# A change to a kernel

A Trainium2 kernel in raw Bass. Each change is traced through the code before it is run; then its result is given, and at the end why.

## The inputs

From the reference program:

~~~python
D_MODEL = 1024
BATCH = 1
SEQ = 128
DEPTH = 2
DEC_BATCH = 1
DEC_SEQ = 256
PAST_LEN = 128
GRID_W = 64
N_EVEN = (DEPTH + 1) // 2
N_ODD = DEPTH // 2
CONV_DIM = 512
CONV_K = 3
POOL_WINDOWS = (2, 4, 8, 16)
N_POOL = 4
POOL_DIM = 512
POOL_GROUP = POOL_DIM // N_POOL
EVEN_IN = 3 * CONV_DIM + POOL_DIM
EVEN_MIX = CONV_DIM + POOL_DIM
N_HEADS = 8
QK_NOPE = 128
QK_ROPE = 64
QK_HEAD = QK_NOPE + QK_ROPE
V_DIM = 128
Q_RANK = 384
KV_RANK = 256
ROPE_THETA = 10000.0
Q_BLOCK = 128
FNET_GROUPS = 4
FNET_GROUP_DIM = 64
FNET_DIM = FNET_GROUPS * FNET_GROUP_DIM
ODD_IN = Q_RANK + KV_RANK + QK_ROPE + FNET_DIM
ODD_MIX = N_HEADS * V_DIM + FNET_DIM
D_FF = 2816
N_EXPERTS = 8
TOP_K = 2
D_FF_EXPERT = 1792
ALPHA = (2 * DEPTH) ** 0.25
BETA = (8 * DEPTH) ** -0.25
LN_EPS = 1e-5
RMS_EPS = 1e-6
kernel_name = "hybrid_diffusion_prefix_trunk_step"
~~~

The reference program's inputs, by name, type and shape:

~~~text
x_prompt: float32 [1, 128, 1024]
x_sample: float32 [1, 256, 1024]
cache_ckv: float32 [1, 1, 128, 256]
cache_kpe: float32 [1, 1, 128, 64]
c: float32 [1, 1024]
c_ctx: float32 [1024]
ada_w: float32 [2, 1024, 6144]
ada_b: float32 [2, 6144]
ln_g: float32 [2, 2, 1024]
ln_b: float32 [2, 2, 1024]
ev_w_in: float32 [1, 1024, 2048]
ev_conv_w: float32 [1, 3, 512]
ev_pool_w: float32 [1, 4, 128, 128]
ev_pool_scale: float32 [1, 512]
ev_w_out: float32 [1, 1024, 1024]
ffn_w_gate: float32 [1, 1024, 2816]
ffn_w_up: float32 [1, 1024, 2816]
ffn_w_down: float32 [1, 2816, 1024]
od_w_in: float32 [1, 1024, 960]
od_q_norm: float32 [1, 384]
od_kv_norm: float32 [1, 256]
od_w_q_b: float32 [1, 384, 1536]
od_w_kv_b: float32 [1, 256, 2048]
od_fnet_w: float32 [1, 256, 256]
od_w_out: float32 [1, 1280, 1024]
moe_router: float32 [1, 1024, 8]
moe_w_gate: float32 [1, 8, 1024, 1792]
moe_w_up: float32 [1, 8, 1024, 1792]
moe_w_down: float32 [1, 8, 1792, 1024]
~~~

## The kernel

This version passes the check below. Parts that the changes do not touch are left out, as marked.

~~~python
from contextlib import ExitStack
import numpy as np
import concourse.bass as bass
from concourse import mybir
F32 = mybir.dt.float32
F32R = mybir.dt.float32r
I32 = mybir.dt.int32
ALU = mybir.AluOpType
ACT = mybir.ActivationFunctionType
AX = mybir.AxisListType
P = 128
D = 1024
KD = D // P
SEQ, DEC, PAST = 128, 256, 128
TOK = SEQ + DEC
NG = TOK // P
# ... lines 17 to 28 left out
NE = 8
# ... lines 30 to 36 left out
NPANEL = 6 * D // PANEL
UCOL = 256
UNITS_FF = FF // UCOL
UNITS_E = FFE // UCOL
CODES = 3 * NE
# ... lines 42 to 44 left out
    at, out = 0, {}
# ... lines 46 to 49 left out
def base_constants():
    n = np.arange(P)
    row = lambda v: np.tile(np.asarray(v, np.float32)[None, :], (P, 1))
    cand = [(e, r) for e in range(NE) for r in (1, 2)]
    return columns([
# ... lines 55 to 58 left out
        ("expert", row(np.tile(np.arange(NE), NG))),
        ("item", row(np.arange(TABLE))),
        ("cand_code", row([e + NE * r for e, r in cand])),
        ("cand_expert", row([e for e, _ in cand])),
        ("base", row([j if j < NE else 0 for j in range(TABLE)])),
# ... lines 64 to 88 left out
def pool_counts():
    out = np.zeros((NPOOL, TOK), np.float32)
    for w, win in enumerate(WINDOWS):
        at = 0
# ... lines 93 to 103 left out
        n, at = self.n, self.n % RING
# ... lines 105 to 110 left out
class Ring:
    def __init__(self):
        self.landed, self.used, self.units = [0] * 4, [0] * 4, {}
    def unit(self, name, slot, dmas):
        before = self.used[slot]
        self.landed[slot] += 16 * dmas
        self.used[slot] += 1
# ... lines 118 to 125 left out
def plan():
    r = Ring()
    for p in range(NPANEL):
        r.unit(("ada", p), p % 4, 1)
# ... lines 130 to 133 left out
    for n, at in ((8, 2), (9, 3), (10, 1), (11, 2)):
        r.unit(("ada", n), at, 1)
    before_ff = list(r.used)
    for name, at in ((("ada", 12), 1), (("odin", 0), 2), (("odin", 1), 3), (("ada", 13), 0)):
        r.unit(name, at, 1)
    pair = (list(r.landed), list(r.used))
    for i in range(NH // 2):
        r.unit(("pair", i), 3, PAIR_DMAS)
    for name, at in ((("odout", 0), 1), (("odout", 1), 2), (("ada", 15), 3), (("ada", 14), 1)):
# ... lines 143 to 149 left out
def build(nc, x_prompt, x_sample, cache_ckv, cache_kpe, c, c_ctx, ada_w, ada_b, ln_g, ln_b, ev_w_in, ev_conv_w,
          ev_pool_w, ev_pool_scale, ev_w_out, ffn_w_gate, ffn_w_up, ffn_w_down, od_w_in, od_q_norm, od_kv_norm,
          od_w_q_b, od_w_kv_b, od_fnet_w, od_w_out, moe_router, moe_w_gate, moe_w_up, moe_w_down,
          base_rows, odd_rows, dft_rows, pool_inv, y_prompt, y_sample, new_ckv, new_kpe):
    ctx = ExitStack()
    with ctx:
        def sb(name, shape, dt=F32):
            return ctx.enter_context(nc.sbuf_tensor("sb_" + name, shape, dt))
        def sem(name):
            return ctx.enter_context(nc.semaphore(name))
        gate_rows = nc.dram_tensor("gate_rows", (DEPTH, 4, D), F32, kind="Internal").ap()
        WR = sb("ring", [P, 4, SLOT])
# ... lines 162 to 164 left out
        AS = nc.alloc_sbuf_tensor_at("sb_split_acts", [P, SLOT], F32R, offset=ring_at + 12 * SLOT)
        X = sb("x", [P, NG, D])
        HT = sb("ht", [P, KD, TOK])
        GB = sb("gate_rows", [P, 2, D])
        LG = sb("ln_gain", [P, D])
        LB = sb("ln_bias", [P, D])
        T = sb("temp", [P, D])
        CST = sb("constants", [P, BASE_ROWS.shape[1]])
        MT = sb("mod_cols", [P, DEPTH, 6 * KD, 2])
        ROWS = sb("rows", [NROWS, P])
        BROWS = sb("mod_bias_rows", [DEPTH * 6 * KD, P])
        COLS = sb("cols", [P, NROWS])
        BCOLS = sb("mod_bias", [P, DEPTH * 6 * KD])
# ... lines 178 to 183 stand in the diff
        scratch_at = nc.sbuf_base - 4 * SCRATCH
        PS = ctx.enter_context(nc.psum_tensor("ps", [P, 8, 512], F32))
        def cst(name, rows=P):
            at, n = BASE[name]
            return CST[0:rows, at:at + n]
        ident = cst("ident")
        def carve(*parts):
            at, out = 0, []
            for n in parts:
                out.append(SCR[:, at:at + n])
                at += n
            assert at <= SCRATCH, at
            return out
        ZW, UW = SEQ + DEC + 4, SEQ + DEC + 32
        UX, UB, Z, UP, ICNT, SA, SBB, CV, MIX, PW = carve(
            4 * TOK, 4 * TOK, 4 * ZW, 4 * UW, 4 * TOK, UW, UW, ZW, 8 * TOK, 4 * P)
# ... lines 200 to 205 left out
        SIL, HF = carve(TOK, TOK)
        HFS = nc.alloc_sbuf_tensor_at("sb_split_hidden", [P, 2, 2, TOK], F32R, offset=scratch_at + 4 * 1024)
        HX = AS[:, :].rearrange("p (s k n) -> p s k n", s=2, k=KD)
        (U, KDUP, CK, QHT, CKT, KPT, OC, FNW, GT, AT) = carve(
            NG * ODD_IN, 4 * P, KVR, 3 * TOK, 2 * 512, 512, ODD_ROWS.shape[1], 2 * FD, 2 * TOK, 4992)
        DC = AT[:, 2304:2304 + DFT_ROWS.shape[1]]
        KVN = AT[:, 3600:3600 + KVR]
        U, KDUP, QHT, CKT, FNW, GT = (r4(a, n) for a, n in ((U, NG), (KDUP, 4), (QHT, 3), (CKT, 2), (FNW, 2), (GT, 2)))
        FA = r4(AT[:, 0:2 * 768], 2)
        FT = r4(AT[:, 1536:1536 + 2 * TOK], 2)
        cut = np.cumsum([0, 2 * TOK, TOK, 256, 1024, 1024, 2 * TOK, 2 * TOK])
        QN, QP, RT, KT, VV, PB, PTB = (AT[:, int(a):int(b)] for a, b in zip(cut[:-1], cut[1:]))
# ... lines 218 to 225 stand in the diff
        YS = AS[:, 2 * D + 2 * UCOL:4 * D + 2 * UCOL].rearrange("p (s n) -> p s n", s=2)
        PT = AS[:, 4 * D + 2 * UCOL:4 * D + 2 * UCOL + TOK]
        landed = [sem(f"landed{s}") for s in range(4)]
        used = [sem(f"used{s}") for s in range(4)]
        names = """cst_in rows_in x_in stored lnp_in pw_in icnt_in oddc_in cache_in kvn_in
            fnw_in rout_in out_done kv_out rows_t cols_ready sc_ready mm_a mm_b st_a st_b cols_t cols_done mt_ready
            xt_t ht_a ht_d u_ps u_act u_dve z_pad mix_conv pp_ready pm_ps mix_pool y_ps var_ready sd_ready ln_x
            g_ps up_ps sil ff_h odi_ps odu ssq odn kd_ready odt_ps odt_a rot_ps kpt_ready f1_ps fa f2_ps ft
            f3_ps gt pj_ps pj_a pj_d qrot_ps qp_ready s_ps nmax e_done p_ready pt_ps pt_ready o_ps o_ready
            lg_ps hkt_ps hk d_ready ex_ready m_ready pos_ps tab_ready pos_ready
            gu_ps esil eh t_ps yd ysb y_lo x_last pg_ready ptt_ps pt_sb cb_ps cb_done mp_ready disp_ps xe_done
            gates_t gates_out x_full hi_done lo_done w_used hx_hi hx_lo fh_hi fh_lo xe_hi eht_hi eht_lo
            dve_chain act_chain pool_chain""".split()
        s = {n: sem(n) for n in names}
        (cst_in, rows_in, x_in, stored, lnp_in, pw_in, icnt_in, oddc_in, cache_in, kvn_in,
         fnw_in, rout_in, out_done, kv_out, rows_t, cols_ready, sc_ready, mm_a, mm_b, st_a, st_b, cols_t, cols_done, mt_ready,
         xt_t, ht_a, ht_d, u_ps, u_act, u_dve, z_pad, mix_conv, pp_ready, pm_ps, mix_pool, y_ps, var_ready, sd_ready,
         ln_x, g_ps, up_ps, sil, ff_h, odi_ps, odu, ssq, odn, kd_ready, odt_ps, odt_a, rot_ps, kpt_ready,
         f1_ps, fa, f2_ps, ft, f3_ps, gt, pj_ps, pj_a, pj_d, qrot_ps, qp_ready, s_ps, nmax, e_done, p_ready, pt_ps,
         pt_ready, o_ps, o_ready, lg_ps, hkt_ps, hk, d_ready, ex_ready, m_ready, pos_ps, tab_ready, pos_ready,
         gu_ps, esil, eh, t_ps, yd, ysb, y_lo, x_last, pg_ready, ptt_ps, pt_sb, cb_ps, cb_done, mp_ready, disp_ps,
         xe_done, gates_t, gates_out, x_full, hi_done, lo_done, w_used, hx_hi, hx_lo, fh_hi, fh_lo, xe_hi, eht_hi, eht_lo,
         dve_chain, act_chain, pool_chain) = (s[n] for n in names)
        raw_in = [sem(f"raw_in{r}") for r in range(RING)]
        ring, ring_before_ff, pair_base = plan()
# ... lines 251 to 270 left out
        MIXER_PANELS = -(-2 * D // PANEL)
        COMBOS = [(h, qt) for h in range(2) for qt in range(NG)]
        NC6 = len(COMBOS)
# ... lines 274 to 280 left out
        def more_items(eng):
            eng.wait_ge(tab_ready, 1)
            return eng.value_load(TAB[0:1, 0:1], min_val=NE - 1, max_val=TABLE - 4)
# ... lines 284 to 286 left out
        def _(sp):
            def free(name):
                sl, _, before = ring.units[name]
                if before:
                    sp.wait_ge(used[sl], before)
# ... lines 292 to 302 left out
            def gate_up_piece(piece, gate, up, more=0):
# ... lines 304 to 306 left out
                sp.dma_start(dst[:, :, 0:UCOL], gate).then_inc(raw_in[at], 16)
                sp.dma_start(dst[:, :, UCOL:2 * UCOL], up).then_inc(raw_in[at], 16)
# ... lines 309 to 316 left out
            def ff_gate_up(piece, u, c):
                cols = bass.ds(u * UCOL, UCOL)
                gate_up_piece(piece, fg[:, 2 * c:2 * c + 2, cols], fu[:, 2 * c:2 * c + 2, cols], more=int(c == 0))
            def ff_down(piece, u, b):
                down_piece(piece, fd[:, bass.ds(u, 1), b, :])
            def moe_gate_up(piece, e, u, c, more=0):
                one, rows, cols = bass.ds(e, 1), slice(2 * c * P, (2 * c + 2) * P), slice(u * UCOL, (u + 1) * UCOL)
                gate_up_piece(piece, moe_w_gate[0, one, rows, cols].rearrange("e (k p) n -> p (e k) n", p=P),
                              moe_w_up[0, one, rows, cols].rearrange("e (k p) n -> p (e k) n", p=P), more)
# ... lines 326 to 336 left out
            def ada(n):
                l, p = divmod(n, NPANEL)
                load(("ada", n), ada_w[l, :, p * PANEL:(p + 1) * PANEL])
            sp.dma_start(CST[:, :], base_rows).then_inc(cst_in, 16)
            sp.wait_ge(rows_in, 128)
            for n in range(NPANEL):
                ada(n)
# ... lines 344 to 350 left out
            for n in (8, 9):
                ada(n)
            sp.wait_ge(used[0], ring_before_ff[0])
            for c in range(4):
                ff_gate_up(FF_FIRST[c], 0, c)
            for n in (10, 11):
                ada(n)
# ... lines 358 to 366 left out
            ada(12)
            for t in range(2):
                load(("odin", t), od_w_in[0, :, t * 480:(t + 1) * 480])
            ada(13)
            qb = od_w_q_b[0].rearrange("(k p) (h c) -> p k h c", p=P, h=NH)
            kvb = od_w_kv_b[0].rearrange("(k p) (h c) -> p k h c", p=P, h=NH)
            with sp.Fori(0, NH // 2) as i:
                sp.wait_ge(used[3], i + pair_base[1][3])
# ... lines 375 to 387 left out
            sp.wait_ge(used[0], ring.used[0])
            for c in range(4):
                moe_gate_up(E_FIRST[c], 0, 0, c)
            ada(15)
            ada(14)
            moe_item(0, 0, 1)
            more = more_items(sp)
            with sp.Fori(0, more) as j:
                e = sp.value_load(TAB[0:1, bass.ds(j + 2 + TABLE, 1)], min_val=0, max_val=NE - 1)
                e_next = sp.value_load(TAB[0:1, bass.ds(j + 3 + TABLE, 1)], min_val=0, max_val=NE - 1)
# ... lines 398 to 403 left out
            sp.wait_ge(kv_out, 32)
        @block.gpsimd
        def _(pool):
# ... lines 407 to 421 left out
            def gain_bias(done):
                pool.wait_ge(lnp_in, 48 * (done + 1))
                for g in range(NG if done < 2 * DEPTH - 1 else 1):
                    pool.wait_ge(ln_x, NG * done + g + 1)
                    if done < 2 * DEPTH - 1:
                        pool.wait_ge(xt_t, 2 * NG * (done + 1) + 2 * g + 2)
                    ch(pool.tensor_tensor(X[:, g, :], X[:, g, :], LG[:, :], ALU.mult))
# ... lines 429 to 434 stand in the diff
            pool.wait_ge(icnt_in, 16)
            pool.wait_ge(z_pad, 2)
            for g, win in enumerate(WINDOWS):
                pool.wait_ge(u_act, g + 1)
                src, width, step, bufs = UP[:, g, :], UW, 1, (SA, SBB)
                while step < win:
                    width -= step
# ... lines 442 to 447 left out
                for tok, at, n in SEGU:
                    last = pool.tensor_tensor(PP[:, g, tok:tok + n], PP[:, g, tok:tok + n], UP[:, g, at:at + n], ALU.subtract)
# ... lines 450 to 465 left out
            for p in range(2 * NG):
                g, b = divmod(p, 2)
                if p == 0:
                    pool.wait_ge(odu, 2 * NG)
                last = pool.tensor_copy(KDUP[:, g if g == 0 else g + 1, b * ROPE:(b + 1) * ROPE],
                                        U[:, g, QR + KVR:QR + KVR + ROPE])
            last.then_inc(kd_ready, 1)
# ... lines 473 to 481 stand in the diff
            gain_bias(3)
        @block.scalar
        def _(act):
            act.dma_start(ROWS[19:27, :], c_ctx.rearrange("(t p) -> t p", p=P)).then_inc(rows_in, 16)
            act.dma_start(ROWS[27:35, :], latent_cond).then_inc(rows_in, 16)
            act.dma_start(ROWS[0:12, :], ev_conv_w[0].rearrange("k (t p) -> (k t) p", p=P)).then_inc(rows_in, 16)
# ... lines 488 to 501 left out
            def modulate(st):
                l, j = divmod(st, 2)
                act.wait_ge(mt_ready, st) if st else act.wait_ge(cols_done, MIXER_PANELS)
                for q in (0, 1, 2, 3, 5):
                    g, half = divmod(q, 2)
                    cond = min(g, 1)
                    act.wait_ge(xt_t, 2 * NG * st + q + 1)
                    for b in range(4):
                        k = half * 4 + b
                        last = nc.scalar.activation(HT[:, k, g * P:(g + 1) * P], PS[:, q, b * P:(b + 1) * P], ACT.Identity,
                                                    scale=MT[:, l, (3 * j + 1) * KD + k, cond:cond + 1],
                                                    bias=MT[:, l, 3 * j * KD + k, cond:cond + 1])
                    last.then_inc(ht_a, 1)
            modulate(0)
            for t in range(12):
                act.wait_ge(u_ps, t + 1)
                if t >= 4:
                    dst = (UX, UB)[t // 4 - 1]
                    nc.scalar.copy(dst[:, t % 4, :], PS[:, t % 4, 0:TOK]).then_inc(u_act, 1)
# ... lines 521 to 525 left out
            for g in range(NPOOL):
                act.wait_ge(pm_ps, g + 1)
                nc.scalar.activation(MIX[:, 4 + g, :], PS[:, 6 + g % 2, 0:TOK], ACT.Identity,
                                     scale=COLS[:, 12 + g:13 + g]).then_inc(mix_pool, 1)
            sqrt_ln(1)
            modulate(1)
# ... lines 532 to 536 left out
                nc.scalar.copy(WS[:, at, 0, :], RAW[:, at, :]).then_inc(hi_done, 1)
            def ff_hidden(f, b):
                act.wait_ge(g_ps, f + 1)
                nc.scalar.activation(SIL, PS[:, 6, 0:TOK], ACT.Silu).then_inc(sil, 1)
                act.wait_ge(ff_h, f + 1)
                nc.scalar.copy(HFS[:, b, 0, :], HF).then_inc(fh_hi, 1)
            act.wait_ge(ht_d, 2)
# ... lines 544 to 552 stand in the diff
            ff_hidden(1, 1)
            with act.Fori(0, FF_ITERS) as i:
                for b in range(2):
                    for c in range(RING):
                        high(ff_piece(i * 2 + b, c), ff_used(i * 2 + b, c))
                    ff_hidden(i * 4 + (2 + 2 * b), 0)
                    ff_hidden(i * 4 + (3 + 2 * b), 1)
            high(FF_LAST, FF_LAST_USED)
            sqrt_ln(4)
            modulate(2)
# ... lines 563 to 577 left out
            for q in range(6):
                act.wait_ge(odt_ps, q + 1)
                if q < 3:
                    ins = nc.scalar.activation(QHT[:, q, :], PS[:, q, 0:TOK], ACT.Identity, scale=COLS[:, 16 + q:17 + q])
# ... lines 582 to 585 left out
                ins.then_inc(odt_a, 1)
            act.wait_ge(o_ready, 1)
            with act.Fori(0, NH // 2) as i:
                for q in range(3):
                    act.wait_ge(pj_ps, i * 7 + q + 1)
                    nc.scalar.copy(QN[:, q, :] if q < 2 else QP, PS[:, q, 0:TOK]).then_inc(pj_a, 1)
                for cc in range(NC6 + 2):
# ... lines 593 to 598 stand in the diff
                    if cc >= 2:
                        b = cc - 2
                        n = P * (keys(COMBOS[b][1])[1] - keys(COMBOS[b][1])[0])
                        act.wait_ge(pt_ps, i * NC6 + b + 1)
                        nc.scalar.copy(PTB[:, b % 2, 0:n], PS[:, 2 + b % 2, 0:n]).then_inc(pt_ready, 1)
            sqrt_ln(8)
            modulate(3)
            for q in range(2 * NG):
                g, half = divmod(q, 2)
                act.wait_ge(hkt_ps, q + 1)
                nc.scalar.copy(HK[:, g, half * 512:(half + 1) * 512], PS[:, 1 + q, :]).then_inc(hk, 1)
            act.wait_ge(d_ready, 1)
            nc.scalar.activation(MS[:, 3:6], MS[:, 0:3], ACT.Exp).then_inc(ex_ready, 1)
            def dispatched(i):
                act.wait_ge(disp_ps, i + 1)
                nc.scalar.copy(XES[:, 0, :], PS[:, 4:6, :].rearrange("p a n -> p (a n)")).then_inc(xe_hi, 1)
            def y_out(i):
                act.wait_ge(yd, i)
                nc.scalar.copy(YS[:, 0, :], PS[:, 2:4, :].rearrange("p a n -> p (a n)")).then_inc(ysb, 1)
            def item(i, first):
                for u in range(UNITS_E):
                    v = i * UNITS_E + u
                    act.wait_ge(gu_ps, v + 1)
                    nc.scalar.activation(ESIL, PS[:, 0, 0:UCOL], ACT.Silu).then_inc(esil, 1)
# ... lines 623 to 629 left out
                    nc.scalar.copy(EHS[:, 0, :], PS[:, 1, 0:UCOL]).then_inc(eht_hi, 1)
# ... lines 631 to 633 left out
            for at in (1, 2):
                act.wait_ge(used[at], ring.used[at])
            for c in range(4):
                high(E_FIRST[c], None)
            act.wait_ge(used[3], ring.used[3])
# ... lines 639 to 645 left out
        def _(dve):
# ... lines 647 to 659 left out
            ch(last)
            def ada(group, between={}):
                def cols(n):
                    l, p = divmod(n, NPANEL)
                    k = PANEL // P
                    at = l * 6 * KD + p * k
                    dve.wait_ge(cols_t, n + 1)
# ... lines 667 to 678 stand in the diff
                        between[n]()
                cols(group[-1])
                for n in GATES_AT.get(group[-1], ()):
                    a = slice(2 * (n % 2), 2 * (n % 2) + 2)
                    dve.wait_ge(gates_t, GATES_AT[group[-1]][-1] + 1)
                    if n >= 2:
                        dve.wait_ge(stored, 16 * (n - 1))
                    V.tensor_copy(GS[:, a, :], PS[0:KD, 6, 256 * (n % 2):256 * (n % 2) + 256].rearrange("k (a p) -> k a p", a=2))\
                        .then_inc(gates_out, 1)
                for st in FOLDS_AT.get(group[-1], ()):
                    l, j = divmod(st, 2)
                    dve.wait_ge(cols_done, group[-1] + 1)
                    lg, lb = (COLS[:, at + (st - 1) * KD:at + st * KD].unsqueeze(2).broadcast_to([P, KD, 2]) for at in (35, 67))
                    shift, scale = (MT[:, l, (3 * j + i) * KD:(3 * j + i + 1) * KD, :] for i in range(2))
                    tmp = T[:, 0:2 * KD].rearrange("p (k c) -> p k c", c=2)
                    ch(V.tensor_tensor(tmp, scale, lb, ALU.mult))
                    ch(V.tensor_tensor(shift, shift, tmp, ALU.add))
                    V.tensor_tensor(scale, scale, lg, ALU.mult).then_inc(mt_ready, 1)
# ... lines 697 to 704 left out
            def layer_norm(st, n_sd, y_of):
# ... lines 706 to 717 left out
                def normalise(g):
# ... lines 719 to 721 left out
                    V.tensor_scalar(x, x, SM[:, 28 + 2 * g:29 + 2 * g], SM[:, 2 * g + 1:2 * g + 2], ALU.subtract, ALU.mult)\
# ... lines 723 to 737 left out
            def modulate(st):
                l, j = divmod(st, 2)
                dve.wait_ge(mt_ready, st) if st else dve.wait_ge(cols_done, MIXER_PANELS)
                dve.wait_ge(xt_t, 2 * NG * st + 5)
                for k in range(4):
                    last = V.tensor_scalar(HT[:, k, 2 * P:3 * P], PS[:, 4, k * P:(k + 1) * P],
                                           MT[:, l, (3 * j + 1) * KD + k, 1:2], MT[:, l, 3 * j * KD + k, 1:2],
                                           ALU.mult, ALU.add)
                last.then_inc(ht_d, 1)
            ada(range(NPANEL), {3: lambda: modulate(0)})
# ... lines 748 to 754 left out
            for ct in range(4):
                w = ZW - 2
                tap = lambda k: COLS[:, 4 * k + ct:4 * k + ct + 1]
                if ct:
                    dve.wait_ge(mix_conv, ct)
                ch(V.tensor_scalar(CV[:, 0:w], Z[:, ct, 0:w], tap(0), None, ALU.mult))
                ch(V.scalar_tensor_tensor(CV[:, 0:w], Z[:, ct, 1:1 + w], tap(1), CV[:, 0:w], ALU.mult, ALU.add))
                ch(V.scalar_tensor_tensor(CV[:, 0:w], Z[:, ct, 2:2 + w], tap(2), CV[:, 0:w], ALU.mult, ALU.add))
                for tok, at, n in SEGZ:
# ... lines 764 to 770 stand in the diff
                V.tensor_tensor(WS[:, at, 1, :], RAW[:, at, :], WS[:, at, 0, :].bitcast(F32), ALU.subtract)\
                    .then_inc(lo_done, 1)
            def ff_hidden(f, b):
                dve.wait_ge(sil, f + 1)
                dve.wait_ge(up_ps, f + 1)
                if not (isinstance(f, int) and f == 0):
                    dve.wait_ge(fh_lo, f)
# ... lines 778 to 786 stand in the diff
            ff_hidden(1, 1)
            with dve.Fori(0, FF_ITERS) as i:
                for b in range(2):
                    for c in range(RING):
                        low(ff_piece(i * 2 + b, c))
                    ff_hidden(i * 4 + (2 + 2 * b), 0)
                    ff_hidden(i * 4 + (3 + 2 * b), 1)
            low(FF_LAST)
            layer_norm(1, 4, y_psum(1))
            modulate(2)
            ada([12])
# ... lines 798 to 818 left out
            for g in range(NG):
                for b in range(FG):
                    j = g * FG + b
                    part = U[:, g, f0 + b * FGD:f0 + (b + 1) * FGD]
                    last = V.tensor_scalar(part, part, T[:, 100 + 6 * j:101 + 6 * j], SM[:, 88 + j:89 + j],
                                           ALU.subtract, ALU.mult)
            last.then_inc(odn, 1)
            ada([13])
# ... lines 827 to 839 left out
            for j in range(2):
                dve.wait_ge(f2_ps, j + 1)
                V.tensor_copy(FT[:, j, :], PS[:, 4 + j, 0:TOK]).then_inc(ft, 1)
            for j in range(2):
                dve.wait_ge(f3_ps, j + 1)
                V.tensor_copy(GT[:, j, :], PS[:, j, 0:TOK]).then_inc(gt if j == 0 else o_ready, 1)
            per = 2 + NC6 * 2
            base = ch.n
            with dve.Fori(0, NH // 2) as i:
                ch.n = i * per + base
                for q in range(3, 7):
                    dve.wait_ge(pj_ps, i * 7 + q + 1)
                    dst = KT[:, q - 3, :] if q < 5 else VV[:, 2 * (q - 5):2 * (q - 5) + 2, :].rearrange("p a n -> p (a n)")
                    V.tensor_copy(dst, PS[:, q, :]).then_inc(pj_d, 1)
# ... lines 854 to 860 stand in the diff
                        dve.wait_ge(s_ps, i * NC6 + cc + 1)
                        ch(V.reduce_max(mx, PS[:, cc % 2, 0:n], AX.X))
                        V.tensor_scalar(nm, mx, -SCALE, None, ALU.mult).then_inc(nmax, 1)
                    if 1 <= cc <= NC6:
                        b = cc - 1
                        n = P * (keys(COMBOS[b][1])[1] - keys(COMBOS[b][1])[0])
                        den = SM[:, 106 + b % 2:107 + b % 2]
                        dve.wait_ge(e_done, i * NC6 + b + 1)
# ... lines 869 to 876 stand in the diff
                                      PS[:, 4 + b % 2:5 + b % 2, 0:P]).then_inc(o_ready, 1)
            ch.n = base + per * (NH // 2)
            layer_norm(2, 8, y_psum(2))
            ada([14])
            modulate(3)
            b3 = lambda a: a.unsqueeze(2).broadcast_to([P, NG, NE])
            cut = iter(range(8, 900, 24))
            take = lambda: MS[:, next(cut) + 4:][:, 0:24].rearrange("p (g e) -> p g e", g=NG)
            L, EQ, VI, K1, K2, L2, G, G2, M, PMX = (take() for _ in range(10))
            small = MS[:, 270:300]
            m1, m2, im, w1, w2 = (small[:, 3 * j:3 * j + 3] for j in range(5))
            eidx = cst("expert").rearrange("p (g e) -> p g e", g=NG)
            dve.wait_ge(lg_ps, 1)
            ch(V.tensor_copy(L, PS[:, 0, 0:24].rearrange("p (g e) -> p g e", g=NG)))
            def best(src, m, k):
                ch(V.tensor_reduce(m, src, AX.X, ALU.max))
                ch(V.tensor_tensor(EQ, src, b3(m), ALU.is_equal))
                ch(V.scalar_tensor_tensor(VI, EQ, -100.0, eidx, ALU.mult, ALU.add))
                ch(V.tensor_reduce(im, VI, AX.X, ALU.min))
                ch(V.tensor_tensor(k, VI, b3(im), ALU.is_equal))
            best(L, m1, K1)
            ch(V.scalar_tensor_tensor(L2, K1, -1e30, L, ALU.mult, ALU.add))
            best(L2, m2, K2)
            V.tensor_tensor(M, K1, K2, ALU.add).then_inc(m_ready, 1)
            V.tensor_tensor(MS[:, 0:3], m2, m1, ALU.subtract).then_inc(d_ready, 1)
            V.memset(YACC.rearrange("p a n -> p (a n)"), 0.0).then_inc(cb_done, 1)
            dve.wait_ge(ex_ready, 1)
            ch(V.tensor_scalar(w1, MS[:, 3:6], 1.0, None, ALU.add))
            ch(V.reciprocal(w1, w1))
            ch(V.tensor_tensor(w2, MS[:, 3:6], w1, ALU.mult))
# ... lines 907 to 909 left out
            ada([15])
# ... lines 911 to 913 left out
            posa = POSA.rearrange("p (r e g) -> p r e g", r=3, e=NE)
            ga = GA.rearrange("p (r e g) -> p r e g", r=3, e=NE)
# ... lines 916 to 919 left out
            row = lambda at, n: MS[0:1, at:at + n]
# ... lines 921 to 926 left out
            ch(V.scalar_tensor_tensor(IX, PF, float(NE), EX, ALU.add, ALU.mult))
# ... lines 928 to 930 left out
            ch(V.tensor_scalar(TF[:, 0:1], PF[:, 15:16], float(NE - 1), None, ALU.add))
# ... lines 932 to 941 left out
            def one_hot(dst, i, signal):
                code = dve.value_load(TAB[0:1, bass.ds(i + 1, 1)] if not isinstance(i, int) else TAB[0:1, i + 1:i + 2],
                                      min_val=0, max_val=CODES - 1)
                for g in range(NG):
                    at = bass.ds(code * NG + g, 1)
                    last = V.tensor_scalar(dst[:, g, :], cst("iota"), POSA[:, at], None, ALU.is_equal)
                last.then_inc(signal, 1)
                return code
            def turned(i):
                dve.wait_ge(ptt_ps, i)
                V.tensor_copy(PT[:, :], PS[:, 6, 0:TOK]).then_inc(pt_sb, 1)
                dve.wait_ge(ysb, i)
                V.tensor_tensor(YS[:, 1, :], PS[:, 2:4, :].rearrange("p a n -> p (a n)"), YS[:, 0, :].bitcast(F32),
                                ALU.subtract).then_inc(y_lo, 1)
            def combined(j, q, code):
                g, half = divmod(q, 2)
                y = YACC[:, g, half * 512:(half + 1) * 512]
                dve.wait_ge(cb_ps, j * 2 * NG + q + 1)
                V.scalar_tensor_tensor(y, PS[:, 6 + q % 2, :], GA[:, bass.ds(code * NG + g, 1)], y, ALU.mult, ALU.add)\
                    .then_inc(cb_done, 1)
            def dispatched(i):
                dve.wait_ge(xe_hi, i + 1)
                V.tensor_tensor(XES[:, 1, :], PS[:, 4:6, :].rearrange("p a n -> p (a n)"), XES[:, 0, :].bitcast(F32),
                                ALU.subtract).then_inc(xe_done, 1)
            def item(i, first, j=0):
                dve.wait_ge(disp_ps, i + 1)
                one_hot(PM, i + 1, mp_ready)
                code = None if first else one_hot(PG, j, pg_ready)
                for u in range(UNITS_E):
                    v = i * UNITS_E + u
                    dve.wait_ge(esil, v + 1)
                    V.tensor_tensor(EH, ESIL, PS[:, 0, UCOL:2 * UCOL], ALU.mult).then_inc(eh, 1)
# ... lines 974 to 980 left out
                    V.tensor_tensor(EHS[:, 1, :], PS[:, 1, 0:UCOL], EHS[:, 0, :].bitcast(F32), ALU.subtract)\
# ... lines 982 to 989 left out
            one_hot(PM, 0, mp_ready)
# ... lines 991 to 996 left out
            code = one_hot(PG, more, pg_ready)
# ... lines 998 to 1002 left out
            layer_norm(3, 11, lambda g: YACC[:, g, :])
        @block.tensor
        def _(pe):
            mm, tr = nc.tensor.matmul, nc.tensor.transpose
# ... lines 1007 to 1011 left out
            def ada(group, after=None, between={}):
                def turn(n):
                    pe.wait_ge(st_a, n + 1)
                    pe.wait_ge(st_b, n + 1)
                    for k in range(PANEL // P):
                        last = tr(PS[:, 7, 384 + 2 * k:386 + 2 * k], STG[:, n % 2, k * P:(k + 1) * P], ident[0:2, 0:2])
                        if k == 0:
                            release(last, ("ada", n))
                    last.then_inc(cols_t, 1)
                for n in group:
                    w = slot(("ada", n)).rearrange("p (k n) -> p k n", k=KD)
                    wait_unit(pe, ("ada", n))
                    if n:
                        pe.wait_ge(st_a, n)
                    for h in range(2):
                        if h and n > group[0]:
                            pe.wait_ge(cols_done, n)
                        for k in range(KD):
                            if (h, k) == (0, 4) and n > group[0]:
                                turn(n - 1)
                            last = mm(PS[0:2, 6 + h, 0:384], SC[:, k, :], w[:, k, h * 384:(h + 1) * 384],
                                      start=(k == 0), stop=(k == KD - 1))
                            if (n, h, k) == (group[0], 0, 0) and after:
                                release(last, after)
                        last.then_inc((mm_a, mm_b)[h], 1)
                    if n in between:
                        between[n]()
                turn(group[-1])
                pe.wait_ge(cols_done, group[-1] + 1)
                for n in GATES_AT.get(group[-1], ()):
                    l, j = divmod(n, 2)
                    for cond in range(2):
                        at = (2 * j + cond) * P
                        last = tr(PS[0:KD, 6, at:at + P], MT[:, l, (3 * j + 2) * KD:(3 * j + 3) * KD, cond], ident)
                    last.then_inc(gates_t, 1)
            def release(ins, name):
                ins.then_inc(used[ring.units[name][0]], 1)
            def x_turned(st, after=None):
                for q in range(2 * NG):
# ... lines 1051 to 1058 left out
                    last.then_inc(xt_t, 1)
# ... lines 1060 to 1063 left out
            ada(range(NPANEL), between={3: lambda: x_turned(0)})
            h_ready(0)
            for t in range(16):
# ... lines 1067 to 1071 left out
                for k in range(KD):
                    last = mm(PS[:, t % 4, 0:TOK], w[:, k, (t % 4) * P:(t % 4 + 1) * P], HT[:, k, :],
# ... lines 1074 to 1077 left out
                if t == 11:
                    pe.wait_ge(pw_in, 16)
                    for g in range(NPOOL):
# ... lines 1081 to 1083 left out
                        mm(PS[:, 6 + g % 2, 0:TOK], PW[:, g, :], PP[:, g, :], start=True, stop=True).then_inc(pm_ps, 1)
            def project_out(units, per, lhs, ready, after=None):
                n = len(units) * per
                for k in range(n):
                    w = slot(units[k // per])[:, 0:per * D].rearrange("p (k n) -> p k n", k=per)
# ... lines 1089 to 1091 left out
                    for g in range(NG):
                        for h in range(2):
                            last = mm(PS[:, 2 * g + h, :], lhs(k)[:, g * P:(g + 1) * P], w[:, k % per, h * 512:(h + 1) * 512],
# ... lines 1095 to 1108 left out
            ada(range(8, 12), ("evout", 1), {8: lambda: x_turned(1)})
            h_ready(1)
            def product(out, left, right, start, stop):
                (lh, ll), (rh, rl) = left, right
                first = mm(out, lh, rh, start=start, stop=False)
                mm(out, lh, rl, start=False, stop=False)
                return first, mm(out, ll, rh, start=False, stop=stop)
            def halves(buf, *at):
                return buf[(slice(None), 0) + at], buf[(slice(None), 1) + at]
            def gate_up_w(piece, k, cols):
                at = (k % 2) * 2 * UCOL
                return tuple(WS[:, piece[1], part, at + cols.start:at + cols.stop] for part in range(2))
            def down_w(piece, h):
                return tuple(WS[:, piece[1], part, h * 512:(h + 1) * 512] for part in range(2))
            def ff_gate_up(f, b, four):
                if not (isinstance(f, int) and f == 0):
                    pe.wait_ge(ff_h, f)
                for j, sig in enumerate((g_ps, up_ps)):
                    for k in range(KD):
                        if (b, j, k % 2) == (0, 0, 0):
                            pe.wait_ge(lo_done, four[k // 2][0] + 1)
                        if isinstance(f, int) and (f, j) == (0, 0):
                            pe.wait_ge(hx_lo, k + 1)
                        cols = slice(j * UCOL + b * P, j * UCOL + (b + 1) * P)
                        _, last = product(PS[:, 6 + j, 0:TOK], gate_up_w(four[k // 2], k, cols), halves(HX, k),
# ... lines 1134 to 1164 left out
            ada([12])
            h_ready(2)
            for q in range(2 * NG):
# ... lines 1168 to 1171 left out
                for k in range(KD):
                    last = mm(PS[:, q, 0:480], HT[:, k, g * P:(g + 1) * P], w[:, k, :], start=(k == 0), stop=(k == KD - 1))
# ... lines 1174 to 1194 left out
            ada([13], ("odin", 1), {13: latents_turned})
            pe.wait_ge(oddc_in, 32)
            pe.wait_ge(odt_a, 6)
            mm(PS[:, 6, 0:DEC], odc("rot"), KPT[:, 2 * P:4 * P], start=True, stop=True).then_inc(rot_ps, 1)
# ... lines 1199 to 1201 left out
            for j in range(2):
                cols = slice(f0 + j * P, f0 + (j + 1) * P)
                mm(PS[:, 2 * j, 0:256], U[:, 0, cols], dft("prompt"), start=True, stop=True).then_inc(f1_ps, 1)
                for k in range(2):
                    last = mm(PS[:, 2 * j + 1, :], U[:, 1 + k, cols], dl[:, k, :], start=(k == 0), stop=(k == 1))
                last.then_inc(f1_ps, 1)
            for j in range(2):
                pe.wait_ge(fa, 2 * j + 2)
                for lo, n, a in ((0, SEQ, 0), (SEQ, DEC, 256)):
                    mm(PS[:, 4 + j, lo:lo + n], odc("chan_cos"), FA[:, j, a:a + n], start=True, stop=False)
                    last = mm(PS[:, 4 + j, lo:lo + n], odc("chan_nsin"), FA[:, j, a + n:a + 2 * n], start=False, stop=True)
# ... lines 1213 to 1215 left out
            for j in range(2):
                for k in range(2):
                    last = mm(PS[:, j, 0:TOK], FNW[:, k, j * P:(j + 1) * P], FT[:, k, :], start=(k == 0), stop=(k == 1))
# ... lines 1219 to 1224 left out
            with pe.Fori(0, NH // 2) as i:
                pe.wait_ge(landed[3], i * 16 * PAIR_DMAS + (pair_base[0][3] + 16 * PAIR_DMAS))
                pe.wait_ge(o_ready, i * NC6 + 1)
                for h in range(2):
                    for k in range(3):
                        last = mm(PS[:, h, 0:TOK], wq[:, k, h, :], QHT[:, k, :], start=(k == 0), stop=(k == 2))
                    last.then_inc(pj_ps, 1)
                for k in range(3):
                    last = mm(PS[:, 2, 0:TOK], wp[:, k, :], QHT[:, k, :], start=(k == 0), stop=(k == 2))
                last.then_inc(pj_ps, 1)
                for h in range(2):
                    for k in range(2):
                        last = mm(PS[:, 3 + h, :], wk[:, k, h, :], CKT[:, k, :], start=(k == 0), stop=(k == 1))
                    last.then_inc(pj_ps, 1)
                for kg in range(4):
                    for k in range(2):
                        last = mm(PS[:, 5 + kg // 2, (kg % 2) * 256:(kg % 2 + 1) * 256], CKT[:, k, kg * P:(kg + 1) * P],
                                  wv[:, k, :], start=(k == 0), stop=(k == 1))
                    if kg % 2:
                        last.then_inc(pj_ps, 1)
                pe.wait_ge(pj_a, i * 3 + 3)
# ... lines 1246 to 1252 stand in the diff
                        if cc >= 2:
                            pe.wait_ge(e_done, i * NC6 + cc - 1)
                        first = mm(PS[:, cc % 2, 0:hi - lo], QN[:, h, qt * P:(qt + 1) * P], KT[:, h, lo:hi],
                                   start=True, stop=False)
                        if cc == 0:
# ... lines 1258 to 1272 stand in the diff
                        if b >= 2:
                            pe.wait_ge(o_ready, i * NC6 + b)
                        for j in range(hi - lo):
                            last = mm(PS[:, 4 + b % 2, 0:P], VV[:, lo + j, h * P:(h + 1) * P], PTB[:, b % 2, j * P:(j + 1) * P],
                                      start=(j == 0), stop=(j == hi - lo - 1))
                        last.then_inc(o_ps, 1)
            def attn_ready(k):
                if k == 0:
                    pe.wait_ge(o_ready, NC6 * NH // 2 + 1)
                    pe.wait_ge(gt, 1)
            project_out([("odout", 0), ("odout", 1)], 5, lambda k: HT[:, k, :] if k < 8 else GT[:, k - 8, :], attn_ready)
# ... lines 1284 to 1293 stand in the diff
                g, half = divmod(q, 2)
                for b in range(4):
                    last = tr(PS[:, 1 + q, b * P:(b + 1) * P], HT[:, half * 4 + b, g * P:(g + 1) * P], ident)
                last.then_inc(hkt_ps, 1)
            pe.wait_ge(hk, 2 * NG)
            ada([15])
            pe.wait_ge(m_ready, 1)
            mask = MS[:, 8 + 4 + 8 * 24:8 + 4 + 9 * 24].rearrange("p (g e) -> p g e", g=NG)
            for g in range(NG + 1):
                for b in range(min(g + 1, NG)):
                    m = cst("before") if b == g else cst("ones")
                    last = mm(PS[:, 0, g * NE:(g + 1) * NE], m, mask[:, b, :], start=(b == 0), stop=(b == min(g, NG - 1)))
# ... lines 1306 to 1309 left out
            def dispatch(i):
# ... lines 1311 to 1313 left out
                for k in range(KD):
                    for g in range(NG):
                        last = mm(PS[:, 4 + k // 4, (k % 4) * P:(k % 4 + 1) * P], HK[:, g, k * P:(k + 1) * P], PM[:, g, :],
                                  start=(g == 0), stop=(g == NG - 1))
                last.then_inc(disp_ps, 1)
            def gate_up(i, u):
                if not (isinstance(i, int) and i == 0 and u == 0):
                    pe.wait_ge(eh, i * UNITS_E + u)
                for k in range(KD):
# ... lines 1323 to 1328 left out
                    _, last = product(PS[:, 0, :], halves(XES, slice(k * P, (k + 1) * P)),
                                      gate_up_w(piece, k, slice(0, 2 * UCOL)), k == 0, k == KD - 1)
# ... lines 1331 to 1349 left out
            def turn_selection(i):
                pe.wait_ge(pg_ready, i)
                for g in range(NG):
                    last = tr(PS[:, 6, g * P:(g + 1) * P], PG[:, g, :], ident)
# ... lines 1354 to 1356 left out
            def combine(i, j, chunks):
# ... lines 1358 to 1360 left out
                for q in chunks:
# ... lines 1362 to 1364 left out
                    for part in range(2):
                        last = mm(PS[:, 6 + q % 2, :], PT[:, g * P:(g + 1) * P], YS[:, part, half * 512:(half + 1) * 512],
                                  start=(part == 0), stop=(part == 1))
                    last.then_inc(cb_ps, 1)
            def item(i, first, j=0):
                for u in range(UNITS_E):
# ... lines 1371 to 1384 left out
                    for b in range(2):
                        last = tr(PS[:, 1, b * P:(b + 1) * P], EH[:, b * P:(b + 1) * P], ident)
# ... lines 1387 to 1397 left out
_INS = ["x_prompt", "x_sample", "cache_ckv", "cache_kpe", "c", "c_ctx", "ada_w", "ada_b", "ln_g", "ln_b", "ev_w_in",
        "ev_conv_w", "ev_pool_w", "ev_pool_scale", "ev_w_out", "ffn_w_gate", "ffn_w_up", "ffn_w_down", "od_w_in",
        "od_q_norm", "od_kv_norm", "od_w_q_b", "od_w_kv_b", "od_fnet_w", "od_w_out", "moe_router", "moe_w_gate",
        "moe_w_up", "moe_w_down"]
_OUTS = [(1, SEQ, D), (1, DEC, D), (1, 1, SEQ, KVR), (1, 1, SEQ, ROPE)]
# ... lines 1403 to 1417 left out
~~~

## The check

Each version is built for the chip and then run in the instruction-level simulator with its race detector on. The run must end, and the outputs must be finite and agree with the reference within bounds. A version can fail by a data race, a semaphore race, a deadlock, NaN or inf, wrong values, a read of memory that it has not written, or a refusal by the build. The simulator fills memory that was never written with NaN and refuses most reads of bytes that still belong to an earlier tile.

## Change 1, to the kernel above

~~~diff
--- before.py
+++ after.py
@@ -178,6 +178,7 @@
         SC = sb("silu_cond", [P, KD, 2])
         STG = sb("mod_stage", [2, 2, PANEL])
         GS = sb("gate_stage", [KD, 4, P])
+        ROUT = sb("router", [P, KD, NE])
         SM = sb("small", [P, 160])
         TAB = sb("item_table", [1, 1 + 2 * TABLE], I32)
         SCR = sb("scratch", [P, SCRATCH])
@@ -218,8 +219,8 @@
         QN, KT, VV, PB, PTB = (r4(a, n) for a, n in ((QN, 2), (KT, 2), (VV, 4), (PB, 2), (PTB, 2)))
         odc = lambda name: OC[:, ODD[name][0]:ODD[name][0] + ODD[name][1]]
         dft = lambda name: DC[:, DFT[name][0]:DFT[name][0] + DFT[name][1]]
-        (HK, YACC, PM, PG, ESIL, EH, POSA, GA, ROUT, MS) = carve(
-            NG * D, NG * D, TOK, TOK, UCOL, UCOL, CODES * NG, CODES * NG, KD * NE, 900)
+        (HK, YACC, PM, PG, ESIL, EH, POSA, GA, MS) = carve(
+            NG * D, NG * D, TOK, TOK, UCOL, UCOL, CODES * NG, CODES * NG, 900)
         HK, YACC, PM, PG = (r4(a, n) for a, n in ((HK, NG), (YACC, NG), (PM, NG), (PG, NG)))
         XES = AS[:, 0:2 * D].rearrange("p (s n) -> p s n", s=2)
         EHS = AS[:, 2 * D:2 * D + 2 * UCOL].rearrange("p (s n) -> p s n", s=2)
@@ -429,6 +430,7 @@
                     pool.tensor_tensor(X[:, g, :], X[:, g, :], LB[:, :], ALU.add).then_inc(x_full, 1)
             pool.dma_start(PW, ev_pool_w[0].rearrange("g c d -> c g d")).then_inc(pw_in, 16)
             pool.dma_start(ICNT, pool_inv.partition_broadcast(P)).then_inc(icnt_in, 16)
+            pool.dma_start(ROUT[:, :, :], moe_router[0].rearrange("(k p) e -> p k e", p=P)).then_inc(rout_in, 16)
             store_gate(0)
             store_gate(1)
             ln_params(0, 0)
@@ -473,9 +475,6 @@
             pool.wait_ge(odn, 2)
             pool.dma_start(new_ckv[0, 0], U[:, 0, QR:QR + KVR]).then_inc(kv_out, 16)
             pool.dma_start(new_kpe[0, 0], U[:, 0, QR + KVR:QR + KVR + ROPE]).then_inc(kv_out, 16)
-            pool.wait_ge(xt_t, 4 * 2 * NG)
-            pool.dma_start(ROUT.rearrange("p (k e) -> p k e", k=KD),
-                           moe_router[0].rearrange("(k p) e -> p k e", p=P)).then_inc(rout_in, 16)
             gain_bias(2)
             store_gate(3)
             ln_params(1, 1)
@@ -544,9 +543,10 @@
             act.wait_ge(ht_a, 10)
             for k in range(KD):
                 if k == 0:
-                    for at in (1, 2, 3):
-                        act.wait_ge(used[at], ring_before_ff[at])
+                    act.wait_ge(used[3], ring_before_ff[3])
                 nc.scalar.copy(HX[:, 0, k, :], HT[:, k, :]).then_inc(hx_hi, 1)
+            for at in (1, 2):
+                act.wait_ge(used[at], ring_before_ff[at])
             for c in range(5):
                 high(FF_FIRST[c], None)
             ff_hidden(0, 0)
@@ -593,6 +593,8 @@
                     if cc < NC6:
                         n = P * (keys(COMBOS[cc][1])[1] - keys(COMBOS[cc][1])[0])
                         act.wait_ge(nmax, i * NC6 + cc + 1)
+                        if cc >= 2:
+                            act.wait_ge(pt_ps, i * NC6 + cc - 1)
                         nc.scalar.activation(PB[:, cc % 2, 0:n], PS[:, cc % 2, 0:n], ACT.Exp, scale=SCALE,
                                              bias=SM[:, 104 + cc % 2:105 + cc % 2],
                                              accum_out=SM[:, 106 + cc % 2:107 + cc % 2]).then_inc(e_done, 1)
@@ -667,12 +669,12 @@
                     V.tensor_tensor(MT[:, l, p * k:(p + 1) * k, :], PS[:, 7, 384:384 + 2 * k].rearrange("p (k c) -> p k c", c=2),
                                     BCOLS[:, at:at + k].unsqueeze(2).broadcast_to([P, k, 2]), ALU.add).then_inc(cols_done, 1)
                 for n in group:
+                    if n > group[0]:
+                        cols(n - 1)
                     dve.wait_ge(mm_a, n + 1)
                     if n >= 2:
                         dve.wait_ge(cols_t, n - 1)
                     V.tensor_copy(STG[:, n % 2, 0:384], PS[0:2, 6, 0:384]).then_inc(st_a, 1)
-                    if n > group[0]:
-                        cols(n - 1)
                     dve.wait_ge(mm_b, n + 1)
                     V.tensor_copy(STG[:, n % 2, 384:768], PS[0:2, 7, 0:384]).then_inc(st_b, 1)
                     if n in between:
@@ -764,7 +766,11 @@
                     last = V.tensor_tensor(MIX[:, ct, tok:tok + n], CV[:, at - 1:at - 1 + n], UB[:, ct, tok:tok + n], ALU.mult)
                 last.then_inc(mix_conv, 1)
             layer_norm(0, 1, y_psum(0))
-            ada(range(8, 12), {8: lambda: modulate(1)})
+            def split_h():
+                for k in range(KD):
+                    dve.wait_ge(hx_hi, k + 1)
+                    V.tensor_tensor(HX[:, 1, k, :], HT[:, k, :], HX[:, 0, k, :].bitcast(F32), ALU.subtract).then_inc(hx_lo, 1)
+            ada(range(8, 12), {8: lambda: modulate(1), 10: split_h})
             def low(piece):
                 n, at, _ = piece
                 dve.wait_ge(hi_done, n + 1)
@@ -778,9 +784,6 @@
                 V.tensor_tensor(HF, SIL, PS[:, 7, 0:TOK], ALU.mult).then_inc(ff_h, 1)
                 dve.wait_ge(fh_hi, f + 1)
                 V.tensor_tensor(HFS[:, b, 1, :], HF, HFS[:, b, 0, :].bitcast(F32), ALU.subtract).then_inc(fh_lo, 1)
-            for k in range(KD):
-                dve.wait_ge(hx_hi, k + 1)
-                V.tensor_tensor(HX[:, 1, k, :], HT[:, k, :], HX[:, 0, k, :].bitcast(F32), ALU.subtract).then_inc(hx_lo, 1)
             for c in range(5):
                 low(FF_FIRST[c])
             ff_hidden(0, 0)
@@ -854,7 +857,7 @@
                 dve.wait_ge(pj_a, i * 3 + 3)
                 dve.wait_ge(qrot_ps, i + 1)
                 rope(QP[:, P:3 * P], PS[:, 7, 0:DEC], qp_ready)
-                for cc in range(NC6 + 3):
+                for cc in range(NC6 + 4):
                     if cc < NC6:
                         n = P * (keys(COMBOS[cc][1])[1] - keys(COMBOS[cc][1])[0])
                         mx, nm = SM[:, 108 + cc % 2:109 + cc % 2], SM[:, 104 + cc % 2:105 + cc % 2]
@@ -869,8 +872,8 @@
                         ch(V.reciprocal(SM[:, 110 + b % 2:111 + b % 2], den))
                         V.tensor_scalar(PB[:, b % 2, 0:n], PB[:, b % 2, 0:n], SM[:, 110 + b % 2:111 + b % 2], None,
                                         ALU.mult).then_inc(p_ready, 1)
-                    if cc >= 3:
-                        b = cc - 3
+                    if cc >= 4:
+                        b = cc - 4
                         h, qt = COMBOS[b]
                         dve.wait_ge(o_ps, i * NC6 + b + 1)
                         V.tensor_copy(HT[:, bass.ds(i * 2 + h, 1), qt * P:(qt + 1) * P],
@@ -1246,7 +1249,7 @@
                 mm(PS[:, 7, 0:DEC], odc("rot"), QP[:, P:3 * P], start=True, stop=True).then_inc(qrot_ps, 1)
                 pe.wait_ge(pj_d, i * 4 + 4)
                 pe.wait_ge(qp_ready, i + 1)
-                for cc in range(NC6 + 2):
+                for cc in range(NC6 + 3):
                     if cc < NC6:
                         h, qt = COMBOS[cc]
                         lo, hi = (P * v for v in keys(qt))
@@ -1258,15 +1261,15 @@
                             first.then_inc(used[3], 1)
                         mm(PS[:, cc % 2, 0:hi - lo], QP[h * ROPE:(h + 1) * ROPE, qt * P:(qt + 1) * P],
                            KPT[h * ROPE:(h + 1) * ROPE, lo:hi], start=False, stop=True).then_inc(s_ps, 1)
-                    if 1 <= cc <= NC6:
-                        b = cc - 1
+                    if 2 <= cc < NC6 + 2:
+                        b = cc - 2
                         lo, hi = keys(COMBOS[b][1])
                         pe.wait_ge(p_ready, i * NC6 + b + 1)
                         for j in range(hi - lo):
                             last = tr(PS[:, 2 + b % 2, j * P:(j + 1) * P], PB[:, b % 2, j * P:(j + 1) * P], ident)
                         last.then_inc(pt_ps, 1)
-                    if cc >= 2:
-                        b = cc - 2
+                    if cc >= 3:
+                        b = cc - 3
                         h, qt = COMBOS[b]
                         lo, hi = keys(qt)
                         pe.wait_ge(pt_ready, i * NC6 + b + 1)
@@ -1284,10 +1287,9 @@
             ada([14], ("odout", 1), {14: lambda: x_turned(3)})
             h_ready(3)
             pe.wait_ge(rout_in, 16)
-            rw = ROUT.rearrange("p (k e) -> p k e", k=KD)
             for g in range(NG):
                 for k in range(KD):
-                    last = mm(PS[:, 0, g * NE:(g + 1) * NE], HT[:, k, g * P:(g + 1) * P], rw[:, k, :],
+                    last = mm(PS[:, 0, g * NE:(g + 1) * NE], HT[:, k, g * P:(g + 1) * P], ROUT[:, k, :],
                               start=(k == 0), stop=(k == KD - 1))
             last.then_inc(lg_ps, 1)
             for q in range(2 * NG):
~~~

### Trace

1. The hunks in order.
 - ROUT becomes its own SBUF tensor, [128, 8, 8] fp32.
 - `carve` drops ROUT, so MS starts 64 floats earlier.
 - The pool queue loads ROUT right after ICNT.
 - The old load and its `pool.wait_ge(xt_t, 4 * 2 * NG)` go.
 - ACT waits only `used[3]` before the HX copies, then `used[1]` and `used[2]`.
 - ACT's exp gains a `pt_ps` wait.
 - DVE runs `cols(n - 1)` before the `mm_a` wait.
 - `split_h` moves into `ada(range(8, 12))` after n = 10, and its old loop goes.
 - The DVE attention loop runs to NC6 + 4, with the output copy at b = cc - 4.
 - The PE attention loop runs to NC6 + 3, with transposes at b = cc - 2 and PV at b = cc - 3.
 - The router matmul reads ROUT directly.

2. ROUT space. It adds 256 bytes per partition. It is allocated before SCR, so `scratch_at = nc.sbuf_base - 4 * SCRATCH` still points at SCR. The printed tensors sum to roughly 207 KiB of the about 208 KiB usable that the Trainium skill gives, but SCRATCH, TABLE, NROWS and the constant width are in left-out lines, so an exact total cannot be formed. Nothing printed shows an overflow.

3. ROUT data. Only the pool DMA writes it, with `.then_inc(rout_in, 16)`. The PE reads after `pe.wait_ge(rout_in, 16)`, the full count of one DMA. The memory has no earlier owner, so an early load overwrites nothing. Shapes are [p, 8, 8] on both sides.

4. Does the removed xt_t wait of 24 guard anything else? The next call, `gain_bias(2)`, waits `2 * NG * (done + 1) + 2 * g + 2`, which is 20, 22, 24, each before it writes X[:, g]. The wait protected ROUT's old scratch bytes, which no longer exist.

5. MS at its new offset. Carve sizes give 3072 + 3072 + 384 + 384 + 256 + 256 + 72 + 72 = 7568. This region overlays odd-mixer data such as GT or OC. The first printed MS write follows `dve.wait_ge(lg_ps, 1)`, which the PE signals after `project_out` has used GT; PE matmuls complete in order. The PE's `mask` uses MS-relative indices and moves too.

6. HX and the ring. AS starts at `ring_at + 12 * SLOT` bytes and is SLOT floats long, so it is exactly slot 3. HX needs 2·8·384 = 6144 floats, matching a 768-column panel. The last unit there before the feed-forward is `("ada", 9)`. Its release sits on the first transpose in `turn(9)`, behind panel 9's matmuls. `act.wait_ge(used[3], ring_before_ff[3])` therefore covers all HX bytes. WS is first written by `high(FF_FIRST[c], None)`, still after the waits on `used[1]` and `used[2]`.

7. Can `split_h` at n = 10 block? It needs hx_hi. ACT needs ht_a 10, ht_d 2 (DVE `modulate(1)` at n = 8) and the release of panel 9. The PE issues `turn(9)` within panel 10 at (h, k) = (0, 4), waiting st_a 10 and st_b 10, both already made. DVE reaches `split_h` after `mm_b` 11, later than `turn(9)`. ACT needs nothing from panel 11 before hx_hi, and nothing of panel 10 past `turn(9)`. No cycle exists. DVE's own HT columns are ordered by ht_d, then ACT's wait, then hx_hi.

8. DVE `cols` first. For n = 1: `cols(0)` waits cols_t 1, from `turn(0)` during the PE's panel 1. That needs st_a 1 and st_b 1, made at n = 0. The PE then finishes h = 0 and signals mm_a 2; h = 1 waits `cols_done` 1. For n = 11: cols_t 11 needs st_a 11 and st_b 11, made before `split_h`. `cols` reads bank 7 while the PE writes bank 6; the PE returns to bank 7 only after cols_done n, and `turn` enters bank 7 only after st_b. At n = 3 `modulate(0)` needs cols_done 3, and `cols(2)` has now run. The tail `cols(group[-1])` is unchanged.

9. Attention progress, NC6 = 6, first iteration.
 - PE cc = 2: S(2) waits e_done 1, then T(0) waits p_ready 1. DVE gives that at cc = 1 from s_ps 2.
 - ACT cc = 2: nmax 3, pt_ps 1 from T(0), exp(2), copy 0, pt_ready 1.
 - PE cc = 3: S(3) with e_done 2, T(1) with p_ready 2, PV(0) with pt_ready 1.
 - DVE cc = 4: max 4, normalise 3 on e_done 4, copy 0 on o_ps 1.
 - PE cc = 5: S(5), T(3) with p_ready 4, PV(2) with o_ready 2, meaning base 1 plus copy 0.
 - PE cc = 7: T(5) with p_ready 6 from DVE cc = 6, PV(4) with o_ready 4 (copies 0 to 2, done by DVE cc = 6).
 - PE cc = 8: PV(5) with o_ready 5, made at DVE cc = 7 after o_ps 4. DVE finishes copies 4 and 5 at cc = 8, 9.
 ACT's copies run b = 0..5 at cc = 2..7. Each semaphore gets six increments per trip, so later trips match.

10. Is PB overwritten before its transpose? S(cc) now precedes T(cc - 2) on the PE, so nmax no longer implies that transpose. The line `act.wait_ge(pt_ps, i * NC6 + cc - 1)` is exactly T(cc - 2)'s count: cc = 2 gives 1, cc = 5 gives 4. T follows p_ready, so the DVE's in-place normalise is covered as well.

11. PTB and banks 2, 3. T(b) is issued at cc = b + 2, PV(b - 2) at cc = b + 1 after pt_ready b - 1. So bank 2 + b%2 is drained before T(b), and PTB[b%2] has been read before pt_ps b + 1 lets ACT write it. PE in-order completion, stated by the Trainium skill, carries this.

12. Statistics and banks 0, 1, 4, 5. nm for cc is rewritten after DVE's e_done cc - 1 wait at its previous trip. exp(b + 2) rewrites den after nmax b + 3, issued after the chained reciprocal of den(b). S(cc) takes bank cc%2 after exp(cc - 2). PV banks wait for the copy two earlier.

13. Trip boundary. `pe.wait_ge(o_ready, i * NC6 + 1)` needs every earlier output copy, hence PV(5), the PTB copies and all exps. Projection banks 0 to 6 are free. `per = 2 + NC6 * 2` stays right, since the longer range adds no `ch` call.

14. No step ended in a fault. The riskiest new access is ACT's exp into PB[cc % 2] while the transpose now lags; the added pt_ps wait orders it. The remaining doubt is unseen SBUF headroom for 256 bytes. The forecast is a pass.

Verdict before the run: it passes the check (chance of passing: 90 in 100).

### Result

The version failed with a data race.

~~~text
RaceCondition: Single-core race (core 0)
WRITE(sb_scratch) without proper synchronization with prior op READ(sb_scratch) that updates kv_out to 16, but this WRITE only waited on kv_out >= 0. The prior op is SDMA packets on SWDGE queue 0 (qPoolDynamic) engines 0,1,2,3,4,5,6,7,8,9,10,11,12,13,14,15 (#22 on engine 0).
Prior Instruction I-1000 :  PL DMACopy wait:S[odn]>=2 out=[dt.float32@out_2_set:[[256, 128], [1, 256]]] in=[dt.float32@sb_scratch_set+384:[[13600, 128], [1, 256]]] queue=qPoolDynamic mode=Copy oob_is_err=True cce_op=AluOpType.bypass single_packet=False ant_dge_precooked=False  update:S[kv_out]+=16
Current Instruction I-1463 : ACT TensorCopy wait:S[hkt_ps]>=1 out=[dt.float32@sb_scratch_set:[[13600, 128], [1, 512]]] in=[dt.float32@ps_set+512:[[4096, 128], [1, 512]]]  update:S[hk]++1
~~~

## Trying a fix

DMA I-1000, `new_ckv` on the pool queue, reads U from scratch column 384. ACT's I-1463 copies PS into HK, first float 0, 512 wide, over those columns; its hkt_ps wait implies nothing about kv_out. Previously the ROUT load followed both kv_out DMAs on that queue. Its packet writes came after their reads within each ring, and `pe.wait_ge(rout_in, 16)` preceded the HK transposes. Change 1 moved that load ahead of both DMAs, so rout_in no longer orders their reads. Step 4 checked only ROUT's bytes and X. `new_kpe` reads columns 640 to 703, under HK's second half, so a repair must wait for both DMAs: 32. ACT is HK's printed writer, so one wait before its loop serves and keeps the early ROUT load.

~~~diff
--- before.py
+++ after.py
@@ -606,4 +606,5 @@
             sqrt_ln(8)
             modulate(3)
+            act.wait_ge(kv_out, 32)
             for q in range(2 * NG):
                 g, half = divmod(q, 2)
~~~

The full count of 32 proves that both DMAs have finished reading U before ACT writes any HK column. The pool queue issues them after odn 2 and before `gain_bias(2)`, and nothing there needs HK, so no deadlock is expected. SP's final wait on kv_out is also for 32. No space is added. The remaining risk is a second fault in the reordered attention or split loops that this race hid; recounting their printed waits showed none. Chance of passing: 91 in 100.

The patched version passed the check.

The pass confirms that the missing order on `kv_out` was the fault and that no second fault shows in the simulator; the patched version was not run on a chip. The wait cures the race and keeps every hunk of change 1. It gives up only an overlap of the `HK` copies with the two stores. The same wait on the PE, before the `HK` transposes that raise `hkt_ps`, would also serve.

## Why change 1 failed

A read by a DMA is known to be over from its completion semaphore. The Trainium skill gives the exception that protected these lines: within one queue of one engine, a later descriptor's completion means that an earlier one has finished reading. Nothing is ordered across engines, so it was the full 16 of `rout_in`, one from each of the sixteen engines, that showed the stores' reads to be over. Both stores add 16 to `kv_out`, so a wait for 16 proves neither of them complete and a wait for 32 proves both. On a chip nothing printed orders the failing version's pair; with the attention loop between them the store would likely have finished.

The trace in hindsight. Step 4 is true as written but too narrow. It weighed the removed `pool.wait_ge(xt_t, 4 * 2 * NG)` alone, and no step asked what the moved DMA's own completion had proved about the stores to `new_ckv[0, 0]` and `new_kpe[0, 0]`, issued just before it.

Step 3 approved the early load by looking only at `ROUT`'s bytes. Step 5 checked the scratch overlay for `MS` alone; `HK` and `U`, each first in its `carve`, were not compared.

Step 5 was also wrong to name `OC` among the data under `MS`. The parts before `OC` take 6336 floats and those after it 6272, and the message's stride of 13600 is the scratch width, so `OC` ends by float 7328, below 7568. This slip did not cause the failure.

The two carves, the stores and the `HK` copies with no `kv_out` wait were all printed. Step 14's "No step ended in a fault" held only because that comparison was never made. The attention counts in steps 9 to 13 agree with the printed code, and the patched version passed with them unchanged.

To carry over. When a DMA is moved earlier on its queue, list the earlier DMAs whose reads its semaphore had shown to be over, and check that every later overwrite of their source bytes still waits on something that covers them.
